# A change to a kernel

A Trainium2 kernel in raw Bass for eight cores. Each change is traced through the code before it is run; then its result is given, and at the end why.

## The inputs

From the reference program:

~~~python
D_MODEL = 1024
BATCH = 16
SEQ = 256
DEPTH = 2
DEC_BATCH = 4
DEC_SEQ = 1024
GRID_W = 64
GROUP_W = D_MODEL // 4
CONV_W = 31
CHUNK = 128
GMLP_HEADS = 4
GMLP_HD = GROUP_W // GMLP_HEADS
POOL_WINDOWS = (2, 4, 8, 16)
POOL_GROUPS = len(POOL_WINDOWS)
POOL_GW = GROUP_W // POOL_GROUPS
RET_HEADS = 4
RET_HD = GROUP_W // RET_HEADS
RET_CHUNK = 128
ROPE_BASE = 10000.0
D_FF = -(-8 * D_MODEL // (3 * 256)) * 256
IN_COLS = 11 * GROUP_W
EPS = 1e-6
F32 = jnp.float32
def setup_inputs(seed: int = 0) -> dict:
    key = jax.random.key(seed)
    ks = jax.random.split(key, 32)
    nrm = lambda k, shape, s: jax.random.normal(k, shape, F32) * s
    gam = 1.0 - 2.0 ** jnp.linspace(-5.0, -12.0, RET_HEADS, dtype=F32)
    logit = jnp.log(gam) - jnp.log1p(-gam)
    return {
        'x_prompt': nrm(ks[0], (BATCH, SEQ, D_MODEL), 1.0),
        'x_sample': nrm(ks[1], (DEC_BATCH, DEC_SEQ, D_MODEL), 1.0),
        'state_ret': nrm(ks[2], (DEC_BATCH, DEPTH, 2, RET_HEADS, RET_HD, RET_HD), 0.25),
        'c': nrm(ks[3], (DEC_BATCH, D_MODEL), 1.0),
        'c_ctx': nrm(ks[4], (D_MODEL,), 1.0),
        'w_ada': nrm(ks[5], (DEPTH, D_MODEL, 6 * D_MODEL), 0.5 * D_MODEL ** -0.5),
        'b_ada': nrm(ks[6], (DEPTH, 6 * D_MODEL), 0.02),
        'g_norm1': 1.0 + nrm(ks[7], (DEPTH, D_MODEL), 0.02),
        'g_norm2': 1.0 + nrm(ks[8], (DEPTH, D_MODEL), 0.02),
        'w_in': nrm(ks[9], (DEPTH, D_MODEL, IN_COLS), D_MODEL ** -0.5),
        'w_out': nrm(ks[10], (DEPTH, D_MODEL, D_MODEL), D_MODEL ** -0.5),
        'conv_dw': nrm(ks[11], (DEPTH, CONV_W, GROUP_W), CONV_W ** -0.5),
        'conv_b': nrm(ks[12], (DEPTH, GROUP_W), 0.02),
        'conv_ln_g': 1.0 + nrm(ks[13], (DEPTH, GROUP_W), 0.02),
        'conv_ln_b': nrm(ks[14], (DEPTH, GROUP_W), 0.02),
        'conv_pw': nrm(ks[15], (DEPTH, GROUP_W, GROUP_W), GROUP_W ** -0.5),
        'gmlp_ws': nrm(ks[16], (DEPTH, GMLP_HEADS, CHUNK, CHUNK), CHUNK ** -0.5),
        'gmlp_b': 1.0 + nrm(ks[17], (DEPTH, GMLP_HEADS, CHUNK), 0.02),
        'pool_w': nrm(ks[18], (DEPTH, POOL_GROUPS, POOL_GW, POOL_GW), POOL_GW ** -0.5),
        'pool_scale': 1.0 + nrm(ks[19], (DEPTH, GROUP_W), 0.02),
        'ret_decay': logit[None, None, :] + nrm(ks[20], (DEPTH, 2, RET_HEADS), 0.05),
        'w_ffn_in': nrm(ks[21], (DEPTH, D_MODEL, 2 * D_FF), D_MODEL ** -0.5),
        'w_ffn_out': nrm(ks[22], (DEPTH, D_FF, D_MODEL), D_FF ** -0.5),
        'g_final': 1.0 + nrm(ks[23], (D_MODEL,), 0.02),
    }
~~~

## The kernel

This version passes the check below. Parts that the changes do not touch are left out, as marked.

~~~python
import contextlib
import math
import numpy as np
import concourse.bass as bass
import concourse.mybir as mybir
from concourse.bass_utils import run_bass_kernel_spmd
F32 = mybir.dt.float32
BF16 = mybir.dt.bfloat16
ALU = mybir.AluOpType
AF = mybir.ActivationFunctionType
DEPTH = 2
DFF = 2816
# ... lines 13 to 24 stand in the diff
class Sig:
    def __init__(self, prog, name, step=1):
        self.sem = prog.stack.enter_context(prog.nc.semaphore(name))
# ... lines 28 to 31 left out
    def mark(self, *key):
        self.n += self.step
        if self.final:
            assert self.value[key] == self.n, (key, self.n)
        else:
            assert key not in self.value, key
            self.value[key] = self.n
        return self.sem
    def at(self, *key):
        return self.value[key] if self.final else self.value.get(key, 1)
# ... lines 42 to 113 left out
class Ring:
    def __init__(self, prog, name, tiles):
        self.tiles = tiles
        self.order = prog.counts.setdefault(name + "_order", {})
        self.final = prog.final
        self.n = 0
        self.full = Sig(prog, name + "_full")
        self.by_act = Sig(prog, name + "_by_act")
        self.by_dve = Sig(prog, name + "_by_dve")
    def take(self, e, *key):
        if not self.final:
            self.order[key] = self.n
            self.order[self.n] = key
        assert self.order[key] == self.n
        before = self.order.get(self.n - len(self.tiles))
        self.n += 1
        if before is not None:
            reader = self.by_dve if before in self.by_dve.value else self.by_act
            e.wait_ge(reader.sem, reader.at(*before))
        return self.of(*key)
# ... lines 134 to 153 stand in the diff
    per_layer = {k: n // 2 for k, n, _ in CHUNK_KINDS}[kind]
# ... lines 155 to 166 stand in the diff
        return s[:, 0:2816].rearrange("p (j c) -> p j c", j=22)
    return s.rearrange("p (kt c) -> p kt c", kt=8)
def _emit(counts, final):
# ... lines 170 to 180 left out
    with contextlib.ExitStack() as st:
        prog = Prog(nc, st, counts, final)
        T = lambda name, shape, dt: st.enter_context(nc.sbuf_tensor(name, shape, dt))
        xT = T("xT_sb", [128, 8, 1024], F32)
        hT = T("hT", [128, 8, 1024], BF16)
# ... lines 186 to 202 left out
        ones256 = T("ones256", [128, 128], BF16)
# ... lines 204 to 206 left out
        sqb = T("sqb", [128, 8, 512], BF16)
        ntmp = T("ntmp", [128, 4, 512], F32)
        ps = [st.enter_context(nc.psum_tensor("ps%d" % i, [128, 512], F32)) for i in range(8)]
        blk = st.enter_context(nc.Block())
        HS = [slice(0, 512), slice(512, 1024)]
# ... lines 212 to 217 left out
        def spc(name, i, n=1):
            o = SP32_OFF[name][0] + i
            return sp[:, o:o + n]
        flag = SP('flag')
# ... lines 222 to 225 left out
        pwv = SB('conv_pw').rearrange("p (l k c) -> p l k c", l=2, k=2)
        pbd = SB('pool_bd').rearrange("p (l t c) -> p l t c", l=2, t=2)
        A = Arena(arena_t, ARENA_WORDS)
        QK = A.alloc(BF16, [128, 2, 4, 1024])
        vv = A.alloc(BF16, [128, 8, 512])
        Sb = A.alloc(BF16, [128, 8, 4, 64])
        raw = A.alloc(BF16, [128, 2, 2, 512])
        pA = A.alloc(F32, [128, 4, 272])
        pB = A.alloc(F32, [128, 4, 272])
# ... lines 235 to 245 stand in the diff
        cosT = cs_t[:, 0, :]
        sinP = cs_t[:, 1, :]
        A.off = cs_at
        kd = A.alloc(BF16, [128, 8, 4, 128])
        A.off = cs_at
        acc = A.alloc(F32, [128, 2, 1024])
        A.reset()
        act = A.alloc(BF16, [128, 22, 1024])
        sgt = A.alloc(F32, [128, 2, 512])
# ... lines 255 to 261 stand in the diff
        kept = yT[:, 0:2, :].rearrange("p a b -> p (a b)").bitcast(F32).rearrange("p (a b) -> p a b", a=4)
        dpb = yT[:, 4:6, :]
# ... lines 264 to 269 stand in the diff
        turn = Ring(prog, "turn", ps[5:7])
        solo = Ring(prog, "solo", ps[7:8])
# ... lines 272 to 292 left out
        c_bf = Sig(prog, "c_bf")
        c_sq = Sig(prog, "c_sq")
# ... lines 295 to 308 left out
        y_ret = Sig(prog, "y_ret")
        pad_zero = Sig(prog, "pad_zero")
        h_edge = Sig(prog, "h_edge")
# ... lines 312 to 317 left out
        chunk_no = {name: i for i, name in enumerate(chunks)}
        def wview(name):
            return _chunk_view(name, wring[:, slot_of[chunk_no[name]], :])
        def w_here(name):
            i = chunk_no[name]
            return slot_in[slot_of[i]].sem, slot_in[slot_of[i]].at(i)
# ... lines 324 to 329 left out
        def pe_mod(e, l, cc):
            wv = wview(('ada', l, cc)).rearrange("p kt (q g j) -> p kt q g j", q=4, g=4)
            e.wait_ge(*w_here(('ada', l, cc)))
            if (l, cc) == (0, FIRST_MODS[0]):
                e.wait_ge(silu_done.sem, silu_done.at())
            prow = duo.take(e, 'mod', l, cc)
            for kt in range(8):
                for g in range(4):
                    ins = e.matmul(prow[g * 32:(g + 1) * 32, 0:128].rearrange("p (q j) -> p q j", q=4), lhsT=silu_c[:, kt, :],
                                   rhs=wv[:, kt, :, g, :], start=(kt == 0), stop=(kt == 7), tile_position=(0, g * 32), skip_group_check=True)
            ins.then_inc(duo.full.mark('mod', l, cc), 1)
# ... lines 341 to 346 left out
        def pe_project(e, wv_kt, l, w, half, *key, fine=False):
            pst = big.take(e, *key)
            if not fine:
                e.wait_ge(h_done.sem, h_done.at(l, w, half, 7))
            for kt in range(8):
                if fine:
                    e.wait_ge(h_done.sem, h_done.at(l, w, half, kt))
                ins = e.matmul(pst[:], lhsT=wv_kt(kt), rhs=hT[:, kt, HS[half]], start=(kt == 0), stop=(kt == 7))
            ins.then_inc(big.full.mark(*key), 1)
# ... lines 356 to 361 left out
        def pe_heads(e, l):
            for u, (s, h, half) in enumerate(UNITS):
# ... lines 364 to 369 left out
                    e.wait_ge(rope_in.sem, rope_in.at())
                if u > 0:
# ... lines 372 to 378 stand in the diff
            wv = wview(('pool', l))
            e.wait_ge(*w_here(('pool', l)))
# ... lines 381 to 401 left out
        def pe_outer(e, l, g):
            if g == 0:
                e.wait_ge(big.by_act.sem, big.by_act.at('vv', l, 7))
                e.wait_ge(turn.by_dve.sem, turn.by_dve.at('tp', l, 3))
            pU = turn.take(e, 'U', l, g)
            for i in (2 * g, 2 * g + 1):
                for h in range(4):
                    for d in range(2):
                        c = 7 - i if d else i
                        col = (i % 2) * 256 + h * 64
# ... lines 412 to 429 stand in the diff
            for h in range(4):
                for d in range(2):
                    r = slice(d * 64, (d + 1) * 64)
                    ins = e.matmul(ps2[d][:, h * 128:(h + 1) * 128], lhsT=QK[r, 0, h, cs], rhs=QK[r, 1, h, cs], start=True, stop=True,
# ... lines 434 to 454 stand in the diff
            if c == 0:
                e.wait_ge(qd_done.sem, qd_done.at(l, 3))
            e.wait_ge(s_bf.sem, max(s_bf.at(l, c, 0), s_bf.at(l, 7 - c, 1)))
            e.wait_ge(duo.by_dve.sem, duo.by_dve.at('att', l, c, 1))
# ... lines 459 to 472 left out
        def pe_o_mean(e, l, ti, half):
            e.wait_ge(turn.by_act.sem, turn.by_act.at('o', l, ti, half))
            psM = solo.take(e, 'o_mean', l, ti, half)
            e.matmul(psM[:], lhsT=hbd[:], rhs=ob[:, ti, half, :], start=True, stop=True).then_inc(solo.full.mark('o_mean', l, ti, half), 1)
        def pe_o_var(e, l, ti, half):
            e.wait_ge(o_sq.sem, o_sq.at(l, ti, half))
            psV = solo.take(e, 'o_var', l, ti, half)
            e.matmul(psV[:], lhsT=hbd[:], rhs=ob[:, ti, half, :], start=True, stop=True).then_inc(solo.full.mark('o_var', l, ti, half), 1)
# ... lines 481 to 525 stand in the diff
            for c4 in range(4):
                for hl in range(2):
                    h = 2 * ti + hl
                    ins = e.matmul(pst[hl * 64:(hl + 1) * 64, c4 * 128:(c4 + 1) * 128], lhsT=vv[:, half * 4 + c4, h * 64:(h + 1) * 64],
                                   rhs=wsT[:, l, h, :], start=True, stop=True, tile_position=(0, hl * 64))
            ins.then_inc(duo.full.mark('gate', l, ti, half), 1)
        def pe_pm(e, l, ti, half):
            e.wait_ge(pool_d.sem, pool_d.at(l, ti, 1))
            pst = turn.take(e, 'pm', l, ti, half)
            e.matmul(pst[:], lhsT=pbd[:, l, ti, :], rhs=dpb[:, ti, HS[half]], start=True, stop=True).then_inc(
# ... lines 536 to 566 stand in the diff
            for half in range(2):
                e.wait_ge(y_ret.sem, y_ret.at(l, 1, half))
                e.wait_ge(turn.by_act.sem, turn.by_act.at('pm', l, 1, half))
                e.wait_ge(solo.by_act.sem, solo.by_act.at('pw', l, half, 1))
# ... lines 571 to 587 left out
        def pe_ffn(e, l):
            for n, (j, half) in enumerate(FFN_ORDER):
                wv = wview(('ffi', l, j // 2))
                cols = slice(j % 2 * 128, (j % 2 + 1) * 128)
                if j % 2 == 0 and half == 0:
                    e.wait_ge(*w_here(('ffi', l, j // 2)))
                pe_project(e, lambda kt: wv[:, kt, 0, cols], l, 1, half, 'G', l, j, half, fine=(j == 0))
                if n == 0:
                    pe_stats(e, l, 1, 1)
# ... lines 597 to 604 stand in the diff
                    wv = wview(('ffo', l, half, ct))
                    e.wait_ge(*w_here(('ffo', l, half, ct)))
                    pst = big.take(e, 'ffo', l, half, ct)
                    for j in range(22):
                        ins = e.matmul(pst[:], lhsT=wv[:, j, :], rhs=act[:, j, HS[half]], start=(j == 0), stop=(j == 21))
# ... lines 610 to 630 left out
        def x_ready(e, l, w, half, kt):
            if l == 0 and w == 0:
                e.wait_ge(x_in[half][kt].sem, x_in[half][kt].at())
            elif w == 1:
                e.wait_ge(big.by_dve.sem, big.by_dve.at('wo', l, half, kt))
            else:
# ... lines 637 to 642 stand in the diff
        def act_rs(e, l, w, half):
            e.wait_ge(solo.full.sem, solo.full.at('stats', l, w, half))
            e.activation(out=rs_n[:, half, :], in_=solo.of('stats', l, w, half)[:], func=AF.Ln, bias=EPS, scale=1.0).then_inc(
# ... lines 646 to 691 left out
                e.wait_ge(big.full.sem, big.full.at('vv', l, c))
                e.activation(out=vv[:, c, :], in_=big.of('vv', l, c)[:], func=AF.Copy).then_inc(big.by_act.mark('vv', l, c), 1)
        def act_state(e, l, i):
# ... lines 695 to 699 left out
            scale = flag if i in (2, 4, 6) else None
            for d in range(2):
                r = slice(d * 64, (d + 1) * 64)
                c = 7 - i if d else i
                e.activation(out=Sb[r, c, :, :], in_=src[r, :].rearrange("p (h x) -> p h x", h=4), func=AF.Copy,
# ... lines 705 to 735 stand in the diff
            e.activation(out=ob[:, ti, half, :], in_=turn.of('o', l, ti, half)[:], func=AF.Copy).then_inc(
                turn.by_act.mark('o', l, ti, half), 1)
        def act_o_sq(e, l, ti, half):
            e.wait_ge(solo.by_dve.sem, solo.by_dve.at('o_mean', l, ti, half))
            e.activation(out=ob[:, ti, half, :], in_=o_sb[:, ti, half, :], func=AF.Square).then_inc(o_sq.mark(l, ti, half), 1)
        def act_roots(e, l, half):
            e.wait_ge(solo.full.sem, solo.full.at('c_var', l, half))
# ... lines 743 to 751 left out
            e.wait_ge(solo.by_act.sem, solo.by_act.at('o_var', l, 1, half))
            e.activation(out=rsc[:], in_=rsc[:], func=AF.Exp, scale=-0.5).then_inc(rsc_done.mark(l, half), 1)
            for ti in range(2):
                e.activation(out=rso[:, ti, :], in_=rso[:, ti, :], func=AF.Exp, scale=-0.5).then_inc(rso_done.mark(l, ti, half), 1)
# ... lines 756 to 762 stand in the diff
            e.activation(out=sg[:, ti, HS[half]], in_=big.of('sg', l, ti, half)[:], func=AF.Silu).then_inc(
                big.by_act.mark('sg', l, ti, half), 1)
        def act_pw(e, l, half, to):
            e.wait_ge(solo.full.sem, solo.full.at('pw', l, half, to))
            e.wait_ge(st_out.sem, st_out.at(l))
            e.activation(out=yT[:, to, HS[half]], in_=solo.of('pw', l, half, to)[:], func=AF.Copy).then_inc(
                solo.by_act.mark('pw', l, half, to), 1)
        def act_pm(e, l, ti, half):
            e.wait_ge(turn.full.sem, turn.full.at('pm', l, ti, half))
# ... lines 772 to 803 stand in the diff
            act_c_silu(e, l, 1)
            act_pw(e, l, 1, 0)
# ... lines 806 to 895 left out
        def dve_heads(e, l):
            e.wait_ge(cs_in.sem, cs_in.at(l))
            for u, (s, h, half) in enumerate(UNITS):
# ... lines 899 to 901 left out
                e.tensor_tensor(out=raw[:, 1, u % 2, :], in0=pst[:], in1=sinP[:, HS[half]], op=ALU.mult).then_inc(
                    big.by_dve.mark('qk', l, s, h, half), 1)
# ... lines 904 to 910 stand in the diff
            for h in range(4):
                e.wait_ge(turn.full.sem, turn.full.at('tp', l, h))
# ... lines 913 to 937 left out
        def dve_pool_diff(e, l, ti):
            for gl, src in ((0, pA), (1, pB)):
                r = slice(gl * 64, (gl + 1) * 64)
                e.wait_ge(pool_step.sem, pool_step.at(l, ti, 'edge', gl))
                e.scalar_tensor_tensor(out=dpb[r, ti, :].rearrange("p (s x) -> p s x", s=4), in0=src[r, :, 8:264],
                                       scalar=spc('inv_w', ti)[r, :], in1=pp[r, ti, :, 8:264], op0=ALU.mult, op1=ALU.subtract).then_inc(
                    pool_d.mark(l, ti, gl), 1)
        def dve_conv_gate(e, l):
            dve_state(e, l, 0)
# ... lines 947 to 970 stand in the diff
                ins = e.tensor_tensor(out=acc[:, ti, HS[half]], in0=acc[:, ti, HS[half]], in1=solo.of('c_mean', l, half)[:],
                                      op=ALU.subtract)
            ins.then_inc(solo.by_dve.mark('c_mean', l, half), 1)
        def dve_o_mean(e, l, ti, half):
            e.wait_ge(solo.full.sem, solo.full.at('o_mean', l, ti, half))
            e.tensor_tensor(out=o_sb[:, ti, half, :], in0=o_sb[:, ti, half, :], in1=solo.of('o_mean', l, ti, half)[:],
                            op=ALU.subtract).then_inc(solo.by_dve.mark('o_mean', l, ti, half), 1)
# ... lines 978 to 990 left out
                e.wait_ge(big.by_act.sem, big.by_act.at('sg', l, ti, half))
                e.tensor_tensor(out=yT[:, 6 + ti, HS[half]], in0=o_sb[:, ti, half, :], in1=sg[:, ti, HS[half]], op=ALU.mult).then_inc(
                    y_ret.mark(l, ti, half), 1)
        def dve_gate(e, l, ti, half):
            e.wait_ge(duo.full.sem, duo.full.at('gate', l, ti, half))
            e.tensor_tensor(out=s_gmlp[:, ti, HS[half]].rearrange("p (c i) -> p c i", c=4),
                            in0=duo.of('gate', l, ti, half)[:].rearrange("p (c i) -> p c i", c=4),
                            in1=spc('gb_tab', (l * 2 + ti) * 128, 128).unsqueeze(1).to_broadcast([128, 4, 128]),
                            op=ALU.add).then_inc(duo.by_dve.mark('gate', l, ti, half), 1)
        def dve_u(e, l, ti, half):
            e.wait_ge(big.full.sem, big.full.at('u', l, ti, half))
            e.wait_ge(duo.by_dve.sem, duo.by_dve.at('gate', l, ti, half))
# ... lines 1003 to 1044 stand in the diff
                if ct == 2:
                    dve_c_norm(e, l, 1)
# ... lines 1047 to 1060 left out
        def dve_ffn(e, l):
            for n, (j, half) in enumerate(FFN_ORDER):
# ... lines 1063 to 1066 left out
                e.wait_ge(big.by_act.sem, big.by_act.at('G', l, j, half))
                e.tensor_tensor(out=act[:, j, HS[half]], in0=big.of('Up', l, j, half)[:], in1=sgt[:, n % 2, :], op=ALU.mult).then_inc(
# ... lines 1069 to 1076 stand in the diff
                dve_residual(e, l, 0, ct, 'ffo', 40)
            for ct in range(8):
# ... lines 1079 to 1116 left out
        def chunk_read(name):
            kind, l = name[0], name[1]
# ... lines 1119 to 1125 stand in the diff
        def pool_load(e, i):
            name = chunks[i]
# ... lines 1128 to 1140 left out
        def pool_windows(e, l, ti):
# ... lines 1142 to 1161 left out
            for gl, src in ((0, pA), (1, pB)):
                r = slice(gl * 64, (gl + 1) * 64)
                for side in range(2):
                    x = slice(8 + 248 * side, 16 + 248 * side)
                    ins = e.tensor_tensor(out=src[r, :, x], in0=src[r, :, x], in1=edge_tab[r, ti, :, side, :], op=ALU.mult)
# ... lines 1167 to 1173 stand in the diff
                    e.wait_ge(x_in[0][4].sem, x_in[0][4].at())
                elif chunks[i] == ('rq', 0):
# ... lines 1176 to 1200 left out
                    e.wait_ge(big.full.sem, big.full.at('ffo', l - 1, 1, 7))
# ... lines 1202 to 1217 left out
def _lay_out_weights(inp):
    f32 = np.float32
    ada = np.asarray(inp['w_ada'], f32).reshape(2, 8, 128, 12, 512).transpose(0, 3, 2, 1, 4)
    win = np.asarray(inp['w_in'], f32).reshape(2, 8, 128, 2816).transpose(0, 2, 1, 3)
    ret = win[..., 1280:].reshape(2, 128, 8, 6, 4, 64)
    wo = np.asarray(inp['w_out'], f32).reshape(2, 8, 128, 2, 512).transpose(0, 3, 2, 1, 4)
# ... lines 1224 to 1232 stand in the diff
    return {"w_" + kind: np.ascontiguousarray(parts[kind]).reshape(n, 128, words) for kind, n, words in CHUNK_KINDS}
def _host_prepare(inp):
# ... lines 1235 to 1257 left out
        for ti in range(2):
# ... lines 1259 to 1278 left out
    pw = np.asarray(inp['conv_pw'], f32)
# ... lines 1280 to 1285 left out
        for ti in range(2):
# ... lines 1287 to 1313 left out
        for ti in range(2):
# ... lines 1315 to 1323 left out
        spc = sp_common.copy()
# ... lines 1325 to 1368 left out
~~~

## The check

Each version is built for the chip and then run in the instruction-level simulator with its race detector on. The run must end, and the outputs must be finite and agree with the reference within bounds. A version can fail by a data race, a semaphore race, a deadlock, NaN or inf, wrong values, a read of memory that it has not written, or a refusal by the build. The simulator fills memory that was never written with NaN and refuses most reads of bytes that still belong to an earlier tile.

## Change 1, to the kernel above

~~~diff
--- before.py
+++ after.py
@@ -13,12 +13,16 @@
 EPS = 1e-6
 FFN_ORDER = ([(j, half) for half in range(2) for j in range(4)] + [(j, half) for j in range(4, 22) for half in range(2)])
 FIRST_MODS = (2, 3, 0, 1)
+FFN_MODS = FIRST_MODS + (4, 5, 6)
+LATE_MODS = ((6, 7, 8, 9), (7, 8, 9))
+TAP0 = (-4, -4, -4, -3)
+NTAP = (8, 9, 9, 8)
 MODS = [(l, cc) for l in range(DEPTH) for cc in FIRST_MODS + tuple(range(4, 12))]
 H1_AT = (3, 0)
 UNITS = [(s, h, half) for half in range(2) for s in range(2) for h in range(4)]
 LN_KS = math.log(0.125)
 NSLOT = 4
-SLOTW = 4096
+SLOTW = 4352
 ACT_WORDS = 12416
 ARENA_WORDS = 17792
 POOL_W = (2, 4, 8, 16)
@@ -134,20 +138,26 @@
     def of(self, *key):
         return self.tiles[self.order.get(key, 0) % len(self.tiles)]
 CHUNK_KINDS = (('ada', 24, 4096), ('rk', 2, 4096), ('rq', 2, 4096), ('pool', 2, 2048), ('vv', 2, 4096), ('conv', 2, 4096),
-               ('dg', 4, 3968), ('gu', 2, 4096), ('wo', 4, 4096), ('ffi', 22, 4096), ('ffo', 16, 2816))
+               ('dg', 4, 4352), ('gu', 2, 4096), ('wo', 4, 4096), ('ffi', 22, 4096), ('ffo', 16, 2816))
 def _chunk_order():
     order = [(('ada', 0, cc), s) for s, cc in enumerate(FIRST_MODS)]
+    turn = (2, 3, 1, 0)
     for l in range(DEPTH):
-        names = [(('rk', l), 0), (('rq', l), 1), (('ada', l, 4), 2), (('ada', l, 5), 3), (('pool', l), 2), (('vv', l), 3),
-                 (('conv', l), 0), (('dg', l, 0), 1), (('dg', l, 1), 2), (('ada', l, 6), 3), (('ada', l, 7), 0),
-                 (('ada', l, 8), 3), (('ada', l, 9), 0), (('gu', l), 3), (('wo', l, 0), 0), (('wo', l, 1), 1),
-                 (('ffi', l, 0), 2), (('ada', l, 10), 3), (('ffi', l, 1), 3), (('ffi', l, 2), 0), (('ada', l, 11), 1), (('ffi', l, 3), 1)]
+        late = [('ada', l, cc) for cc in LATE_MODS[l]]
+        names = [(('rk', l), 0), (('rq', l), 1)]
+        if l == 0:
+            names += [(('ada', l, 4), 2), (('ada', l, 5), 3)]
+        names += [(('pool', l), 2), (('vv', l), 3), (('conv', l), 0), (('dg', l, 0), 1), (('dg', l, 1), 2), (('gu', l), 3),
+                  (late[0], 0), (late[1], 1), (late[2], 0)]
+        names += [(name, 2) for name in late[3:]]
+        names += [(('wo', l, 0), 1), (('wo', l, 1), 0), (('ffi', l, 0), 2), (('ada', l, 10), 3), (('ffi', l, 1), 3),
+                  (('ffi', l, 2), 1), (('ada', l, 11), 0), (('ffi', l, 3), 0)]
         for jj in range(4, 11):
-            if l == 0 and jj < 8:
-                names.append((('ada', 1, FIRST_MODS[jj - 4]), (jj + 2) % 4))
-            names.append((('ffi', l, jj), (jj + 2) % 4))
-        names += [(('ffo', l, i // 8, i % 8), (1 + i) % 4) for i in range(16)]
-        order += [(name, (slot + l) % 4) for name, slot in names]
+            if l == 0:
+                names.append((('ada', 1, FFN_MODS[jj - 4]), turn[jj % 4]))
+            names.append((('ffi', l, jj), turn[jj % 4]))
+        names += [(('ffo', l, i // 8, i % 8), turn[(i + 3) % 4]) for i in range(16)]
+        order += [(name, (0, 2, 3, 1)[slot] if l else slot) for name, slot in names]
     return order
 def _chunk_row(name):
     kind, l = name[0], name[1]
@@ -155,12 +165,14 @@
     return l * per_layer + (name[-1] if len(name) > 2 else 0)
 def _chunk_view(name, s):
     kind = name[0]
+    if kind != 'dg':
+        s = s[:, 0:4096]
     if kind in ('rk', 'rq', 'gu'):
         return s.rearrange("p (kt t c) -> p kt t c", kt=8, t=4)
     if kind == 'pool':
         return s[:, 0:2048].rearrange("p (kt c) -> p kt c", kt=8)
     if kind == 'dg':
-        return s[:, 0:3968].rearrange("p (k c) -> p k c", k=31)
+        return s.rearrange("p (b k c) -> p b k c", b=4, k=34)
     if kind == 'ffi':
         return s.rearrange("p (kt two c) -> p kt two c", kt=8, two=2)
     if kind == 'ffo':
@@ -235,11 +247,10 @@
         Sbuf = A.alloc(F32, [128, 3, 256])
         stmp = A.alloc(F32, [128, 256])
         rsc = Sbuf[:, 0:2, :].rearrange("p a b -> p (a b)")
-        lnb = A.alloc(BF16, [128, 2, 512])
-        sqc = A.alloc(BF16, [128, 2, 512])
+        cb = A.alloc(BF16, [128, 2, 2, 512])
         assert A.off <= ACT_WORDS, A.off
         A.off = ACT_WORDS
-        hcp = A.alloc(BF16, [128, 2, 4, 286])
+        hcp = A.alloc(BF16, [128, 8, 4, 72])
         pp = A.alloc(F32, [128, 2, 4, 272])
         cs_at = A.off
         cs_t = A.alloc(F32, [128, 2, 1024])
@@ -255,7 +266,6 @@
         assert A.off <= ACT_WORDS, A.off
         A.reset()
         s_gmlp = A.alloc(F32, [128, 2, 1024])
-        sg = A.alloc(BF16, [128, 2, 1024])
         raw_w = raw.rearrange("p a b c -> p (a b c)")
         sigt = raw_w.bitcast(F32).rearrange("p (a b) -> p a b", a=2)
         am = raw_w.rearrange("p (a b) -> p a b", a=2)
@@ -264,6 +274,7 @@
         qd = [yT[:, t, :] for t in (2, 3, 6, 7)]
         o_sb = ntmp.rearrange("p (t h) c -> p t h c", t=2)
         ob = sqb[:, 0:4, :].rearrange("p (t h) c -> p t h c", t=2)
+        sg = sqb[:, 4:8, :].rearrange("p (t h) c -> p t (h c)", t=2)
         rso = rs_n
         big = Ring(prog, "big", ps[0:3])
         duo = Ring(prog, "duo", ps[3:5])
@@ -372,7 +383,7 @@
                     pe_rope(e, l, u - 1)
                 if u == H1_AT[l]:
                     pe_stats(e, l, 0, 1)
-                if u in (10, 13):
+                if l == 0 and u in (10, 13):
                     pe_mod(e, l, 4 + (u - 10) // 3)
             pe_rope(e, l, 15)
         def pe_pool_proj(e, l):
@@ -412,18 +423,27 @@
                         ins = e.matmul(pU[d * 64:(d + 1) * 64, col:col + 64], lhsT=kd[:, c, h, d * 64:(d + 1) * 64],
                                        rhs=vv[:, c, 256 + h * 64:256 + (h + 1) * 64], start=True, stop=True, tile_position=(0, d * 64))
             ins.then_inc(turn.full.mark('U', l, g), 1)
+        def pe_conv_block(e, l, name, q):
+            cv = wview(('conv', l))
+            pst = big.take(e, name, l, q)
+            for b in range(2):
+                c0 = (256 if name == 'a2' else 0) + (2 * q + b) * 32
+                for kt in range(8):
+                    for f in range(4):
+                        ins = e.matmul(pst[f * 32:(f + 1) * 32, b * 256:(b + 1) * 256], lhsT=cv[:, kt, c0:c0 + 32],
+                                       rhs=hT[:, kt, :].rearrange("p (t f) -> p f t", f=4)[:, f, :], start=(kt == 0), stop=(kt == 7),
+                                       tile_position=(0, f * 32), skip_group_check=True)
+            ins.then_inc(big.full.mark(name, l, q), 1)
         def pe_conv_proj(e, l):
-            cv = wview(('conv', l))
             e.wait_ge(*w_here(('conv', l)))
-            for half in range(2):
-                for ti in range(2):
-                    pe_project(e, lambda kt: cv[:, kt, (2 + ti) * 128:(3 + ti) * 128], l, 0, half, 'a2', l, ti, half)
-                    if half == 0 and ti == 0:
-                        pe_outer(e, l, 0)
-                        pe_outer(e, l, 1)
-                    pe_project(e, lambda kt: cv[:, kt, ti * 128:(ti + 1) * 128], l, 0, half, 'a1', l, ti, half)
-                    if half == 0:
-                        pe_outer(e, l, 2 + ti)
+            for q in range(4):
+                pe_conv_block(e, l, 'a2', q)
+                if q == 0:
+                    pe_outer(e, l, 0)
+                    pe_outer(e, l, 1)
+                pe_conv_block(e, l, 'a1', q)
+                if q < 2:
+                    pe_outer(e, l, 2 + q)
         def pe_scores(e, l, c):
             cs = slice(c * 128, (c + 1) * 128)
             ps2 = [duo.take(e, 'att', l, c, d) for d in range(2)]
@@ -434,21 +454,22 @@
                                    tile_position=(d * 64, 0))
                     if h == 3:
                         ins.then_inc(duo.full.mark('att', l, c, d), 1)
-        def pe_taps(e, l, c, part):
-            ti, half = (c // 2) % 2, c // 4
-            if c % 2 == 0 and part == 0:
-                if c < 4:
-                    e.wait_ge(*w_here(('dg', l, ti)))
-                    e.wait_ge(h_edge.sem, h_edge.at(l, ti, 1))
-                big.take(e, 'conv', l, ti, half)
-            pst = big.of('conv', l, ti, half)
+        def pe_taps(e, l, ti, f):
+            if f == 0:
+                e.wait_ge(*w_here(('dg', l, ti)))
+                e.wait_ge(h_edge.sem, h_edge.at(l, ti, 1))
+            if f % 2 == 0:
+                big.take(e, 'conv', l, ti, f // 2)
+            pst = big.of('conv', l, ti, f // 2)
             dg = wview(('dg', l, ti))
-            k0 = (c % 2) * 16 + part * 8
-            for k in range(k0, min(k0 + 8, 31)):
-                ins = e.matmul(pst[:].rearrange("p (s x) -> p s x", s=2), lhsT=dg[:, k, :],
-                               rhs=hcp[:, ti, 2 * half:2 * half + 2, k:k + 256], start=(k == 0), stop=(k == 30))
-            if k == 30:
-                ins.then_inc(big.full.mark('conv', l, ti, half), 1)
+            for d in range(NTAP[f]):
+                x = 4 + TAP0[f] + d
+                for b in range(4):
+                    ins = e.matmul(pst[b * 32:(b + 1) * 32, f % 2 * 256:(f % 2 + 1) * 256].rearrange("p (s t) -> p s t", s=4),
+                                   lhsT=dg[:, b, sum(NTAP[:f]) + d, :], rhs=hcp[:, 4 * ti + b, :, x:x + 64], start=(d == 0),
+                                   stop=(d == NTAP[f] - 1), tile_position=(0, b * 32), skip_group_check=True)
+            if f % 2:
+                ins.then_inc(big.full.mark('conv', l, ti, f // 2), 1)
         def pe_read_out(e, l, c):
             cs = slice(c * 128, (c + 1) * 128)
             oc = slice((c % 4) * 128, (c % 4 + 1) * 128)
@@ -481,45 +502,51 @@
         def pe_c_mean(e, l, half):
             e.wait_ge(c_bf.sem, c_bf.at(l, half))
             psM = solo.take(e, 'c_mean', l, half)
-            e.matmul(psM[:], lhsT=ones256[:], rhs=lnb[:, 0, :], start=True, stop=False)
-            e.matmul(psM[:], lhsT=ones256[:], rhs=lnb[:, 1, :], start=False, stop=True).then_inc(solo.full.mark('c_mean', l, half), 1)
+            e.matmul(psM[:], lhsT=ones256[:], rhs=cb[:, half, 0, :], start=True, stop=False)
+            e.matmul(psM[:], lhsT=ones256[:], rhs=cb[:, half, 1, :], start=False, stop=True).then_inc(solo.full.mark('c_mean', l, half), 1)
         def pe_c_var(e, l, half):
             e.wait_ge(c_sq.sem, c_sq.at(l, half))
             psV = solo.take(e, 'c_var', l, half)
-            e.matmul(psV[:], lhsT=ones256[:], rhs=sqc[:, 0, :], start=True, stop=False)
-            e.matmul(psV[:], lhsT=ones256[:], rhs=sqc[:, 1, :], start=False, stop=True).then_inc(solo.full.mark('c_var', l, half), 1)
+            e.matmul(psV[:], lhsT=ones256[:], rhs=cb[:, half, 0, :], start=True, stop=False)
+            e.matmul(psV[:], lhsT=ones256[:], rhs=cb[:, half, 1, :], start=False, stop=True).then_inc(solo.full.mark('c_var', l, half), 1)
         def pe_pw(e, l, half, to):
             e.wait_ge(hs_done.sem, hs_done.at(l, half, 1))
             pst = solo.take(e, 'pw', l, half, to)
-            e.matmul(pst[:], lhsT=pwv[:, l, 0, to * 128:(to + 1) * 128], rhs=lnb[:, 0, :], start=True, stop=False)
-            e.matmul(pst[:], lhsT=pwv[:, l, 1, to * 128:(to + 1) * 128], rhs=lnb[:, 1, :], start=False, stop=True).then_inc(
+            e.matmul(pst[:], lhsT=pwv[:, l, 0, to * 128:(to + 1) * 128], rhs=cb[:, half, 0, :], start=True, stop=False)
+            e.matmul(pst[:], lhsT=pwv[:, l, 1, to * 128:(to + 1) * 128], rhs=cb[:, half, 1, :], start=False, stop=True).then_inc(
                 solo.full.mark('pw', l, half, to), 1)
+        def pe_sg(e, l, ti, half):
+            gu = wview(('gu', l))
+            if (ti, half) == (0, 0):
+                e.wait_ge(*w_here(('gu', l)))
+            pe_project(e, lambda kt: gu[:, kt, ti, :], l, 0, half, 'sg', l, ti, half)
         def pe_attention(e, l):
+            late = LATE_MODS[l]
             pe_scores(e, l, 0)
             for c in range(8):
-                pe_taps(e, l, c, 0)
-                if c == 0:
-                    pe_mod(e, l, 6)
+                if c < 4:
+                    pe_taps(e, l, c // 2, c % 2 * 2)
+                else:
+                    pe_sg(e, l, c % 2, c // 2 - 2)
+                if c < 7:
+                    pe_scores(e, l, c + 1)
+                if c < 4:
+                    pe_taps(e, l, c // 2, c % 2 * 2 + 1)
+                if c == 3:
+                    pe_mod(e, l, late[0])
                 elif c == 4:
                     pe_c_mean(e, l, 0)
+                    pe_o_mean(e, l, 0, 0)
                 elif c == 5:
+                    pe_mod(e, l, late[1])
                     pe_o_mean(e, l, 1, 0)
+                    pe_c_var(e, l, 0)
                 elif c == 6:
                     pe_o_var(e, l, 0, 0)
-                if c < 7:
-                    pe_scores(e, l, c + 1)
-                pe_taps(e, l, c, 1)
-                if c == 2:
-                    pe_mod(e, l, 7)
-                elif c == 3:
-                    pe_mod(e, l, 8)
-                elif c == 4:
-                    pe_o_mean(e, l, 0, 0)
-                elif c == 5:
-                    pe_c_var(e, l, 0)
-                elif c == 6:
                     pe_o_var(e, l, 1, 0)
-                    pe_mod(e, l, 9)
+                elif c == 7:
+                    pe_c_mean(e, l, 1)
+                    pe_mod(e, l, late[2])
                 pe_read_out(e, l, c)
         def pe_gate(e, l, ti, half):
             pst = duo.take(e, 'gate', l, ti, half)
@@ -536,31 +563,27 @@
                 turn.full.mark('pm', l, ti, half), 1)
         def pe_gated(e, l):
             gu = wview(('gu', l))
-            e.wait_ge(*w_here(('gu', l)))
-            def branch(name, ti, half):
-                t = ti if name == 'sg' else 2 + ti
-                pe_project(e, lambda kt: gu[:, kt, t, :], l, 0, half, name, l, ti, half)
-            branch('sg', 0, 0)
+            late = LATE_MODS[l]
+            def branch(ti, half):
+                pe_project(e, lambda kt: gu[:, kt, 2 + ti, :], l, 0, half, 'u', l, ti, half)
             pe_gate(e, l, 0, 0)
-            branch('sg', 1, 0)
             pe_gate(e, l, 1, 0)
-            branch('u', 0, 0)
-            pe_pw(e, l, 0, 0)
-            branch('u', 1, 0)
-            pe_pw(e, l, 0, 1)
+            branch(0, 0)
+            pe_o_mean(e, l, 0, 1)
+            branch(1, 0)
+            pe_o_mean(e, l, 1, 1)
             pe_pm(e, l, 0, 0)
             pe_pm(e, l, 1, 0)
-            branch('sg', 0, 1)
-            pe_c_mean(e, l, 1)
-            branch('sg', 1, 1)
-            pe_o_mean(e, l, 0, 1)
             pe_gate(e, l, 0, 1)
             pe_gate(e, l, 1, 1)
-            branch('u', 0, 1)
-            pe_o_mean(e, l, 1, 1)
+            branch(0, 1)
+            pe_pw(e, l, 0, 0)
+            pe_pw(e, l, 0, 1)
             pe_pm(e, l, 0, 1)
             pe_pm(e, l, 1, 1)
-            branch('u', 1, 1)
+            branch(1, 1)
+            for cc in late[3:]:
+                pe_mod(e, l, cc)
             pe_c_var(e, l, 1)
         def pe_out_proj(e, l):
             wv = [wview(('wo', l, hh)) for hh in range(2)]
@@ -597,8 +620,8 @@
                 pe_project(e, lambda kt: wv[:, kt, 1, cols], l, 1, half, 'Up', l, j, half, fine=(j == 0))
                 if n == 6:
                     pe_mod(e, l, 11)
-                elif l == 0 and n in (11, 15, 19, 23):
-                    pe_mod(e, 1, FIRST_MODS[n // 4 - 2])
+                elif l == 0 and n in range(11, 39, 4):
+                    pe_mod(e, 1, FFN_MODS[n // 4 - 2])
             for half in range(2):
                 e.wait_ge(big.by_dve.sem, big.by_dve.at('Up', l, 21, half))
                 for ct in range(8):
@@ -637,6 +660,8 @@
                 e.wait_ge(big.by_dve.sem, big.by_dve.at('ffo', l - 1, half, kt))
         def act_sq(e, l, w, half, kt):
             x_ready(e, l, w, half, kt)
+            if w == 1 and half == 0 and kt == 4:
+                e.wait_ge(y_ret.sem, y_ret.at(l, 1, 1))
             if half:
                 e.wait_ge(solo.full.sem, solo.full.at('stats', l, w, 0))
             e.activation(out=sqb[:, kt, :], in_=xT[:, kt, HS[half]], func=AF.Square).then_inc(sq_done.mark(l, w, half, kt), 1)
@@ -705,31 +730,27 @@
                              scale=1.0 if scale is None else scale[r, :]).then_inc(s_bf.mark(l, i, d), 1)
         def act_conv_gate(e, l):
             act_state(e, l, 0)
-            for half in range(2):
-                for ti in range(2):
-                    e.wait_ge(big.full.sem, big.full.at('a2', l, ti, half))
-                    if half:
-                        e.wait_ge(big.by_dve.sem, big.by_dve.at('a1', l, ti, 0))
-                    e.activation(out=sigt[:, ti, :], in_=big.of('a2', l, ti, half)[:], func=AF.Sigmoid).then_inc(
-                        big.by_act.mark('a2', l, ti, half), 1)
-                    i = 1 + 2 * (2 * half + ti)
-                    act_state(e, l, i)
-                    if i < 7:
-                        act_state(e, l, i + 1)
-        def act_conv_out(e, l, ti, half):
-            e.wait_ge(big.full.sem, big.full.at('conv', l, ti, half))
-            e.activation(out=acc[:, ti, HS[half]], in_=big.of('conv', l, ti, half)[:], func=AF.Identity, bias=spc('conv_b', l * 2 + ti),
-                         scale=1.0).then_inc(big.by_act.mark('conv', l, ti, half), 1)
+            for q in range(4):
+                e.wait_ge(big.full.sem, big.full.at('a2', l, q))
+                if q >= 2:
+                    e.wait_ge(big.by_dve.sem, big.by_dve.at('a1', l, q - 2))
+                e.activation(out=sigt[:, q % 2, :], in_=big.of('a2', l, q)[:], func=AF.Sigmoid).then_inc(
+                    big.by_act.mark('a2', l, q), 1)
+                i = 1 + 2 * q
+                act_state(e, l, i)
+                if i < 7:
+                    act_state(e, l, i + 1)
+        def act_conv_out(e, l, ti, pp):
+            e.wait_ge(big.full.sem, big.full.at('conv', l, ti, pp))
+            e.activation(out=acc[:, ti, :].rearrange("p (t f) -> p f t", f=4)[:, 2 * pp:2 * pp + 2, :],
+                         in_=big.of('conv', l, ti, pp)[:].rearrange("p (f t) -> p f t", f=2), func=AF.Identity,
+                         bias=spc('conv_b', l * 2 + ti), scale=1.0).then_inc(big.by_act.mark('conv', l, ti, pp), 1)
         def act_c_bf(e, l, half):
-            e.wait_ge(big.by_act.sem, big.by_act.at('conv', l, 1, half))
-            if half:
-                e.wait_ge(solo.full.sem, solo.full.at('pw', l, 0, 1))
-            e.activation(out=lnb[:], in_=acc[:, :, HS[half]], func=AF.Copy).then_inc(c_bf.mark(l, half), 1)
+            e.wait_ge(big.by_act.sem, big.by_act.at('conv', l, 1, 1))
+            e.activation(out=cb[:, half], in_=acc[:, :, HS[half]], func=AF.Copy).then_inc(c_bf.mark(l, half), 1)
         def act_c_sq(e, l, half):
             e.wait_ge(solo.by_dve.sem, solo.by_dve.at('c_mean', l, half))
-            if half:
-                e.wait_ge(solo.full.sem, solo.full.at('c_var', l, 0))
-            e.activation(out=sqc[:], in_=acc[:, :, HS[half]], func=AF.Square).then_inc(c_sq.mark(l, half), 1)
+            e.activation(out=cb[:, half], in_=acc[:, :, HS[half]], func=AF.Square).then_inc(c_sq.mark(l, half), 1)
         def act_o_out(e, l, ti, half):
             e.wait_ge(turn.full.sem, turn.full.at('o', l, ti, half))
             e.activation(out=o_sb[:, ti, half, :], in_=turn.of('o', l, ti, half)[:], func=AF.Copy)
@@ -756,7 +777,7 @@
         def act_c_silu(e, l, half):
             for ti in range(2):
                 e.wait_ge(c_norm.sem, c_norm.at(l, half, ti))
-                e.activation(out=lnb[:, ti, :], in_=acc[:, ti, HS[half]], func=AF.Silu, bias=spc('ln_b', l * 2 + ti), scale=1.0).then_inc(
+                e.activation(out=cb[:, half, ti, :], in_=acc[:, ti, HS[half]], func=AF.Silu, bias=spc('ln_b', l * 2 + ti), scale=1.0).then_inc(
                     hs_done.mark(l, half, ti), 1)
         def act_sg(e, l, ti, half):
             e.wait_ge(big.full.sem, big.full.at('sg', l, ti, half))
@@ -772,32 +793,30 @@
             e.activation(out=yT[:, 4 + ti, HS[half]], in_=turn.of('pm', l, ti, half)[:], func=AF.Identity,
                          scale=spc('pool_scale', l * 2 + ti)).then_inc(turn.by_act.mark('pm', l, ti, half), 1)
         def act_attention(e, l):
-            act_conv_out(e, l, 0, 0)
-            act_conv_out(e, l, 1, 0)
+            for c in range(4):
+                act_conv_out(e, l, c // 2, c % 2)
             act_c_bf(e, l, 0)
             act_o_out(e, l, 0, 0)
             act_o_out(e, l, 1, 0)
+            act_sg(e, l, 0, 0)
             act_c_sq(e, l, 0)
             act_o_sq(e, l, 0, 0)
             act_o_sq(e, l, 1, 0)
-            act_conv_out(e, l, 0, 1)
+            act_sg(e, l, 1, 0)
+            act_c_bf(e, l, 1)
             act_roots(e, l, 0)
-            act_conv_out(e, l, 1, 1)
+            act_sg(e, l, 0, 1)
+            act_sg(e, l, 1, 1)
             act_c_silu(e, l, 0)
-            act_sg(e, l, 0, 0)
-            act_sg(e, l, 1, 0)
             act_o_out(e, l, 0, 1)
             act_o_out(e, l, 1, 1)
-            act_pw(e, l, 0, 0)
-            act_pw(e, l, 0, 1)
-            act_c_bf(e, l, 1)
-            act_pm(e, l, 0, 0)
-            act_pm(e, l, 1, 0)
-            act_sg(e, l, 0, 1)
-            act_sg(e, l, 1, 1)
             act_o_sq(e, l, 0, 1)
             act_c_sq(e, l, 1)
             act_o_sq(e, l, 1, 1)
+            act_pm(e, l, 0, 0)
+            act_pm(e, l, 1, 0)
+            act_pw(e, l, 0, 0)
+            act_pw(e, l, 0, 1)
             act_pm(e, l, 0, 1)
             act_pm(e, l, 1, 1)
             act_roots(e, l, 1)
@@ -904,7 +923,7 @@
                 if H1_AT[l] <= u < H1_AT[l] + 4:
                     for kt in (2 * (u - H1_AT[l]), 2 * (u - H1_AT[l]) + 1):
                         dve_scale(e, l, 0, 1, kt)
-                if u in (10, 13):
+                if l == 0 and u in (10, 13):
                     dve_mod_fin(e, l, 4 + (u - 10) // 3)
         def dve_keys_queries(e, l):
             kdv = kdec[:].rearrange("p (d h) -> p d h", d=2)
@@ -947,24 +966,23 @@
             dve_state(e, l, 1)
             if l == 0:
                 e.wait_ge(pad_zero.sem, pad_zero.at('h'))
-            for half in range(2):
-                for ti in range(2):
-                    e.wait_ge(big.full.sem, big.full.at('a1', l, ti, half))
-                    e.wait_ge(big.by_act.sem, big.by_act.at('a2', l, ti, half))
-                    e.tensor_tensor(out=hcp[:, ti, 2 * half:2 * half + 2, 15:271],
-                                    in0=big.of('a1', l, ti, half)[:].rearrange("p (s x) -> p s x", s=2),
-                                    in1=sigt[:, ti, :].rearrange("p (s x) -> p s x", s=2), op=ALU.mult).then_inc(
-                        big.by_dve.mark('a1', l, ti, half), 1)
-                    i = 2 + 2 * (2 * half + ti)
-                    if i < 8:
-                        dve_state(e, l, i)
-                        dve_state(e, l, i + 1)
-                    if half:
-                        e.wait_ge(big.by_dve.sem, big.by_dve.at('a1', l, ti, 1))
-                        e.tensor_scalar(out=hcp[:, ti, 1:4, 0:15], in0=hcp[:, ti, 0:3, 256:271], scalar1=flag, scalar2=None,
-                                        op0=ALU.mult).then_inc(h_edge.mark(l, ti, 0), 1)
-                        e.tensor_scalar(out=hcp[:, ti, 0:3, 271:286], in0=hcp[:, ti, 1:4, 15:30], scalar1=flag, scalar2=None,
-                                        op0=ALU.mult).then_inc(h_edge.mark(l, ti, 1), 1)
+            for q in range(4):
+                e.wait_ge(big.full.sem, big.full.at('a1', l, q))
+                e.wait_ge(big.by_act.sem, big.by_act.at('a2', l, q))
+                e.tensor_tensor(out=hcp[:, 2 * q:2 * q + 2, :, 4:68], in0=big.of('a1', l, q)[:].rearrange("p (b s t) -> p b s t", b=2, s=4),
+                                in1=sigt[:, q % 2, :].rearrange("p (b s t) -> p b s t", b=2, s=4), op=ALU.mult).then_inc(
+                    big.by_dve.mark('a1', l, q), 1)
+                i = 2 + 2 * q
+                if i < 8:
+                    dve_state(e, l, i)
+                    dve_state(e, l, i + 1)
+                if q % 2:
+                    blocks = slice(2 * q - 2, 2 * q + 2)
+                    e.wait_ge(big.by_dve.sem, big.by_dve.at('a1', l, q))
+                    e.tensor_scalar(out=hcp[:, blocks, 1:4, 0:4], in0=hcp[:, blocks, 0:3, 64:68], scalar1=flag, scalar2=None,
+                                    op0=ALU.mult).then_inc(h_edge.mark(l, q // 2, 0), 1)
+                    e.tensor_scalar(out=hcp[:, blocks, 0:3, 68:72], in0=hcp[:, blocks, 1:4, 4:8], scalar1=flag, scalar2=None,
+                                    op0=ALU.mult).then_inc(h_edge.mark(l, q // 2, 1), 1)
         def dve_c_mean(e, l, half):
             e.wait_ge(solo.full.sem, solo.full.at('c_mean', l, half))
             for ti in range(2):
@@ -1003,42 +1021,41 @@
             e.tensor_tensor(out=yT[:, 2 + ti, HS[half]], in0=big.of('u', l, ti, half)[:], in1=s_gmlp[:, ti, HS[half]], op=ALU.mult).then_inc(
                 big.by_dve.mark('u', l, ti, half), 1)
         def dve_attention(e, l):
+            late = LATE_MODS[l]
             e.wait_ge(mask_done.sem, mask_done.at(l, 'seg'))
             for c in range(8):
                 for d in range(2):
                     e.wait_ge(duo.full.sem, duo.full.at('att', l, c, d))
                     e.tensor_tensor(out=am[:, c % 2, d * 512:(d + 1) * 512], in0=duo.of('att', l, c, d)[:], in1=dmaskT[:, d, :],
                                     op=ALU.mult).then_inc(duo.by_dve.mark('att', l, c, d), 1)
-                if c == 0:
-                    dve_mod_fin(e, l, 6)
-                elif c == 1:
+                if c == 1:
                     dve_pool_diff(e, l, 1)
-                elif c == 3:
-                    dve_mod_fin(e, l, 7)
                 elif c == 4:
-                    dve_mod_fin(e, l, 8)
-                    dve_pool_diff(e, l, 0)
-                elif c == 5:
+                    dve_mod_fin(e, l, late[0])
                     dve_c_mean(e, l, 0)
                     dve_o_mean(e, l, 0, 0)
-                elif c == 6:
+                elif c == 5:
+                    dve_mod_fin(e, l, late[1])
                     dve_o_mean(e, l, 1, 0)
+                    dve_pool_diff(e, l, 0)
+            dve_c_mean(e, l, 1)
         def dve_gated(e, l):
+            dve_mod_fin(e, l, LATE_MODS[l][2])
+            for ti in range(2):
+                dve_gate(e, l, ti, 0)
             dve_c_norm(e, l, 0)
             dve_o_norm(e, l, 0)
-            dve_mod_fin(e, l, 9)
-            for ti in range(2):
-                dve_gate(e, l, ti, 0)
-            for ti in range(2):
-                dve_u(e, l, ti, 0)
+            dve_u(e, l, 0, 0)
+            dve_o_mean(e, l, 0, 1)
+            dve_u(e, l, 1, 0)
+            dve_o_mean(e, l, 1, 1)
             dve_ret_out(e, l, 0)
-            dve_c_mean(e, l, 1)
-            for ti in range(2):
-                dve_o_mean(e, l, ti, 1)
             for ti in range(2):
                 dve_gate(e, l, ti, 1)
             for ti in range(2):
                 dve_u(e, l, ti, 1)
+            for cc in LATE_MODS[l][3:]:
+                dve_mod_fin(e, l, cc)
         def dve_out_proj(e, l):
             for ct in range(8):
                 dve_residual(e, l, 0, ct, 'wo', 16)
@@ -1069,8 +1086,8 @@
                     big.by_dve.mark('Up', l, j, half), 1)
                 if n == 6:
                     dve_mod_fin(e, l, 11)
-                elif l == 0 and n in (11, 15, 19, 23):
-                    dve_mod_fin(e, 1, FIRST_MODS[n // 4 - 2])
+                elif l == 0 and n in range(11, 39, 4):
+                    dve_mod_fin(e, 1, FFN_MODS[n // 4 - 2])
             if l == 0:
                 dve_decay(e, 1)
             for ct in range(8):
@@ -1119,7 +1136,7 @@
             if kind == 'ada':
                 return duo.full.sem, duo.full.at('mod', l, name[2])
             last = {'rk': lambda: ('qk', l, 0, 3, 1), 'rq': lambda: ('qk', l, 1, 3, 1), 'pool': lambda: ('p', l, 1, 1),
-                    'vv': lambda: ('vv', l, 7), 'conv': lambda: ('a1', l, 1, 1), 'dg': lambda: ('conv', l, name[2], 1),
+                    'vv': lambda: ('vv', l, 7), 'conv': lambda: ('a1', l, 3), 'dg': lambda: ('conv', l, name[2], 1),
                     'gu': lambda: ('u', l, 1, 1), 'wo': lambda: ('wo', l, 1, 4 * name[2] + 3),
                     'ffi': lambda: ('Up', l, 2 * name[2] + 1, 1), 'ffo': lambda: ('ffo', l) + name[2:]}[kind]()
             return big.full.sem, big.full.at(*last)
@@ -1167,7 +1184,7 @@
                 ins.then_inc(pool_step.mark(l, ti, 'edge', gl), 1)
         @blk.gpsimd
         def gpsimd(e):
-            windows_after = {chunk_no[('dg' if ti else 'ada', l, 1 if ti else 8)]: (l, ti) for l in range(DEPTH) for ti in range(2)}
+            windows_after = {chunk_no[('dg', l, 1) if ti else ('ada', l, LATE_MODS[l][1])]: (l, ti) for l in range(DEPTH) for ti in range(2)}
             rope_cols = SPBF_OFF['ident'][0]
             for i in range(len(chunks)):
                 if i == 1:
@@ -1224,9 +1241,15 @@
     ffi = np.asarray(inp['w_ffn_in'], f32).reshape(2, 8, 128, 2, 11, 256).transpose(0, 4, 2, 1, 3, 5)
     ffo = np.asarray(inp['w_ffn_out'], f32).reshape(2, 22, 128, 8, 128).transpose(0, 3, 2, 1, 4)
     dw = np.asarray(inp['conv_dw'], f32).reshape(2, 31, 2, 128)
-    dg = np.zeros((2, 2, 128, 31, 128), f32)
-    p = np.arange(128)
-    dg[:, :, p, :, p] = dw.transpose(3, 0, 2, 1)
+    dg = np.zeros((2, 2, 4, 32, 4, 34, 32), f32)
+    ch = np.arange(32)
+    taps = dw.reshape(2, 31, 2, 4, 32)
+    for f in range(4):
+        for d in range(NTAP[f]):
+            for g in range(4):
+                k = 15 + 4 * (TAP0[f] + d) + g - f
+                if 0 <= k < 31:
+                    dg[:, :, g, ch, :, sum(NTAP[:f]) + d, ch] = taps[:, k].transpose(3, 0, 1, 2)
     parts = dict(ada=ada, rk=ret[:, :, :, (1, 3)].transpose(0, 1, 2, 4, 3, 5), rq=ret[:, :, :, (0, 2)].transpose(0, 1, 2, 4, 3, 5),
                  pool=win[..., 1024:1280], vv=np.concatenate([win[..., 768:1024], win[..., 2304:2560]], -1), conv=win[..., 0:512], dg=dg,
                  gu=np.concatenate([win[..., 2560:2816], win[..., 512:768]], -1), wo=wo, ffi=ffi, ffo=ffo)
~~~

### Trace

1. The diff, hunk by hunk.
   - Constants: `FFN_MODS`, `LATE_MODS`, `TAP0`, `NTAP`; `SLOTW` 4096 to 4352.
   - `_chunk_order`, `_chunk_view`: weight slots reassigned; `dg` becomes [4, 34, 32] per partition.
   - Arena: `lnb`, `sqc` become `cb`; `hcp` becomes [128, 8, 4, 72]; `sg` moves to `sqb[:, 4:8]`.
   - `pe_heads`: mods 4 and 5 for layer 0 only.
   - `pe_conv_block`, `pe_conv_proj`, `pe_taps`: four column tiles per bank, ring `big`.
   - `pe_c_mean`, `pe_c_var`, `pe_pw` read `cb`; new `pe_sg`.
   - `pe_attention`, `pe_gated`: new order of `duo`, `solo`, `big` takes.
   - `pe_ffn`: seven mods of layer 1. `act_sq`: one added wait on `y_ret`.
   - ACT conv gate, conv out, `cb` writers and attention order.
   - DVE heads, conv gate, attention, gated, ffn; `chunk_read` key; `windows_after`; host `dg`.

2. Space. Below `ACT_WORDS`, in 4-byte words: QK 4096, vv 2048, Sb 1024, raw 1024, pA 1088, pB 1088, Sbuf 768, stmp 256, cb 1024, total 12416. That meets `assert A.off <= ACT_WORDS`. Above it: hcp 8*4*72/2 = 1152, pp 2176, cs 2048; 12416 + 5376 = 17792 = `ARENA_WORDS`. It fits exactly. The ring grows by 4 * 256 * 2 bytes = 2 KiB per partition; the full SBUF sum is not printed.

3. Tap layout. `sum(NTAP)` = 34 and 4*34*32 = 4352 = `SLOTW`. For f = 0, `TAP0` = -4 and d runs 0 to 7, so x is 0 to 7; for f = 3, x is 1 to 8, and x + 64 ≤ 72. Host k = 15 + 4(TAP0+d) + g - f: for f = 0, g = 3, d = 7 it is 15 + 12 + 3 = 30, in range. For f = 3, d = 7, g = 0 it is 15 + 16 - 3 = 28, with g = 3 skipped by `if 0 <= k < 31`. The layout agrees.

4. PSUM bits for the taps. Can `start` for f = 1 harm f = 0 in the same bank? The page on PSUM in the Trainium skill says first_mm clears bits, not data, over the bank and written quadrants. f = 0 is finished before f = 1 starts, and the b tiles lie in different quadrants. Closed. `pe_conv_block` has the same shape: b = 0 ends before b = 1.

5. `cb` in place. Does `act_c_sq` overwrite `cb[:, half]` while `pe_c_mean` reads it? It waits `solo.by_dve.at('c_mean', l, half)`, which DVE raises after `solo.full` from that matmul. `act_c_silu` waits `c_norm`, which needs the roots of `c_var`. Both are ordered behind the matmul reads.

6. `sg` over `sqb[:, 4:8]`. `act_sq` of the second norm gains `e.wait_ge(y_ret.sem, y_ret.at(l, 1, 1))` at kt = 4, so the last `sg` read on DVE precedes that overwrite.

7. Slots, layer 0. conv 0, dg0 1, dg1 2, gu 3, ada 6 in 0, ada 7 in 1, ada 8 in 0, ada 9 in 2. ada 7 waits for `('conv', l, 0, 1)`, reached by `pe_taps` ti = 0, f = 3 at c = 1. ada 8 waits for the PE read of ada 6 at c = 3. gu is loaded before them and first needed at c = 4. The load queue has no cycle here.

8. The `duo` ring has two tiles, `ps[3:5]`. `take` does `before = self.order.get(self.n - len(self.tiles))` and waits that tile's reader. PE order after the change: `pe_scores(e, l, 0)`; for each c, taps or `pe_sg`, then `pe_scores(e, l, c + 1)`, then the mod if any, then `pe_read_out`. With layer-relative numbers:
   - att(0) 0, 1; att(1) 2, 3; att(2) 4, 5; att(3) 6, 7; att(4) 8, 9.
   - mod late[0] 10 at c = 3.
   - att(5) 11, 12 at c = 4; att(6) 13, 14 at c = 5.
   - mod late[1] 15 at c = 5; att(7) 16, 17 at c = 6; mod late[2] 18 at c = 7.

9. Is late[0] consistent? Take 10 waits for number 8, att(4, d = 0). DVE at c = 4 runs both att(4) multiplies and only then `dve_mod_fin(e, l, late[0])`. Then att(5, 1), number 12, waits for number 10, already finished by DVE before c = 5. Closed, with PE's position c = 3 paired with DVE's c = 4.

10. Is late[1] consistent? PE at c = 5 runs `pe_sg`, `pe_scores(e, l, 6)` and then `pe_mod(e, l, late[1])`. Take 15 waits for number 13, att(6, d = 0): `e.wait_ge(reader.sem, reader.at(*before))`, whose reader is `duo.by_dve`, marked by the multiply in `dve_attention`. DVE marks att(6, 0) only in its loop trip c = 6. In trip c = 5, after att(5, 0) and att(5, 1), it first runs `elif c == 5: dve_mod_fin(e, l, late[1])`.

11. What does `dve_mod_fin` wait for? Its body is left out. It consumes the mod row that `pe_mod` produces, and `pe_mod` announces that with `duo.full.mark('mod', l, cc)`, issued after the take. The printed call sites all fit this: mod 6 in the old code was issued before `pe_scores(1)` and finished in DVE trip 0; mods 7 and 8 were issued after `pe_scores(c + 1)` and finished in trip c + 1. Reading the row without that wait would be unordered with the matmul.

12. Following it: DVE in trip 5 waits for `duo.full` of mod late[1]. PE before that matmul waits for `duo.by_dve` of att(6, 0), which lies later in the DVE queue. Could an earlier increment satisfy PE? `Sig.at` gives the count at that key in DVE program order, and mod late[1]'s own DVE mark, if any, comes before it. No other engine increments `duo.by_dve`. The skill's page on PSUM calls VectorE's queue strict FIFO, so att(6, 0) cannot pass the blocked instruction.

13. Does anything release either side? The load of ada 7 arrives by step 7, but the wait that blocks is the ring's. ACT and gpsimd touch neither semaphore. The cycle stands in layer 0 on every schedule, with late[1] = 7.

14. Remaining places. In `pe_ffn`, range(11, 39, 4) gives 11 to 35 and n // 4 - 2 gives 0 to 6, matching seven `FFN_MODS`; DVE uses the same n. late[2] is issued at PE c = 7 after att(7), and finished in `dve_gated` after the loop, so take 18's wait on att(7, 0) is met.

15. Weighing: space, tap layout, `cb` and the slots close. The `duo` order for late[1] is a certain cycle between PE and DVE, reached in layer 0. The one unseen line is the wait inside `dve_mod_fin`, which its use requires. The forecast is that the run stops there, deadlocked.

Verdict before the run: it deadlocks (chance of passing: 4 in 100).

### Result

The version deadlocked.

~~~text
DeadlockException: Deadlock detected!
simulate(): machine quiescent with 5 timeline(s) still parked — deadlock:
  Core 0: PE waits for DVE, DVE waits for PE.
  Core 0: PE is stuck at I-1750 (EventSemaphore, just before kernel.py:349): duo_by_dve (Sem105) is 19 and must be >= 21. DVE I-8538 (StreamTranspose, kernel.py:883) would add 1, but comes 2 instructions after I-8536, where DVE is stuck; 44 more instructions would add to it.
  Core 0: DVE is stuck at I-8536 (EventSemaphore, just before kernel.py:883): duo_full (Sem103) is 37 and must be >= 38. PE I-1782 (Matmult, kernel.py:349) would add 1, but comes 32 instructions after I-1750, where PE is stuck; 58 more instructions would add to it.
  Core 0: PL is stuck at I-9501 (EventSemaphore, just before kernel.py:1149): duo_full (Sem103) is 37 and must be >= 38. PE I-1782 (Matmult, kernel.py:349) would add 1, but comes 32 instructions after I-1750, where PE is stuck; 58 more instructions would add to it.
  Core 0: ACT is stuck at I-7457 (EventSemaphore, just before kernel.py:761): solo_by_dve (Sem111) is 2 and must be >= 3. DVE I-8542 (TensorTensor, kernel.py:994) would add 1, but comes 6 instructions after I-8536, where DVE is stuck; 9 more instructions would add to it.
  Core 0: SP is stuck at I-9716 (EventSemaphore, just before kernel.py:1213): hs_done (Sem154) is 0 and must be >= 4. ACT I-7478 (Activation, kernel.py:780) would add 1, but comes 21 instructions after I-7457, where ACT is stuck; 7 more instructions would add to it.
~~~

## Trying a fix

Steps 10 and 12 found it: `duo_by_dve` 19 of 21 is PE's take for `late[1]` waiting for att(6, 0); `duo_full` 37 of 38 is `dve_mod_fin`. DVE must finish it in trip 6, with `dve_o_mean(e, l, 1, 0)`, whose matmul follows that mod on PE.

~~~diff
--- before.py
+++ after.py
@@ -1036,7 +1036,8 @@
                     dve_o_mean(e, l, 0, 0)
                 elif c == 5:
+                    dve_pool_diff(e, l, 0)
+                elif c == 6:
                     dve_mod_fin(e, l, late[1])
                     dve_o_mean(e, l, 1, 0)
-                    dve_pool_diff(e, l, 0)
             dve_c_mean(e, l, 1)
         def dve_gated(e, l):
~~~

PE has issued both att(6) scores before `late[1]`, so DVE can mark them and then finish the mod; att(7, 1) waits for that mark, which precedes trip 7. `c_var` then waits for the o_mean of trip 6, which needs nothing later. The orders of `solo`, `turn` and `big` close through `pe_gated`. The remaining risk is a race or wrong value in the new conv layout or the reused `sqb`, which the deadlock hid. Chance of passing: 77 in 100.

The patched version passed the check.

The run confirms that the cycle is gone and that this order ends with values within bounds; the patched version was not run on a chip. The patch cures the fault: the mod finish now follows att(6, 0) in DVE's queue. Moving `dve_o_mean(e, l, 1, 0)` with it gives up nothing: PE issues that matmul after the take of `late[1]`, so it could not be subtracted before att(6, 0). PE's `c_var` take waits for that subtraction. The forecast on `solo` partly guessed at the left-out bodies of `act_roots` and the norms.

## Why change 1 failed

The rule comes from `take` and the in-order queues (the Trainium skill's PSUM page: VectorE is strict FIFO): on a two-tile ring, the reader of the take two earlier, if it shares the consumer's queue, must precede there the instruction that waits for the new tile. In the old kernel mods 7 and 8, issued after `pe_scores(c + 1)`, were finished in trip c + 1. A chip would hang too, since unsatisfiable semaphore waits do; not run.

The trace in hindsight. The forecast was right, and by the real cause. Step 10 decided it, and step 12's order of the mod's own DVE mark before that of att(6, 0) holds.

Step 13 is false in "ACT and gpsimd touch neither semaphore": `chunk_read` returns `duo.full.sem` for 'ada', and PL is parked on `duo_full`. Pool adds nothing to it, so the cycle stands.

Step 11 rested on the left-out body of `dve_mod_fin`; the result settles it, with DVE waiting there for `duo_full`. Step 5 also leaned on the left-out `c_norm` chain, which the deadlocked run did not settle; the patched version passed with it as it was.

To carry over. When a producer's take on a ring of n tiles is moved among others, number the takes and look at the reader of the take n earlier. If it shares an in-order queue with the instruction that waits for the new tile, it must precede that instruction; if it is on another engine, it must not depend on that instruction.
